# A change to a kernel

A Trainium2 kernel in raw Bass. Each change is traced through the code before it is run; then its result is given, and at the end why.

## The inputs

From the reference program:

~~~python
D_MODEL = 1024
BATCH = 1
SEQ = 512
DEPTH = 2
DEC_BATCH = 1
DEC_SEQ = 32
PAST_LEN = 128
CHUNK = 64
Q_BLOCK = 128
N_A_LAYERS = DEPTH // 2
N_B_LAYERS = DEPTH - N_A_LAYERS
SB_HEAD_DIM = 64
SB_HEADS = D_MODEL // SB_HEAD_DIM
SB_WIDTH = SB_HEADS * SB_HEAD_DIM
MLA_NOPE = 128
MLA_ROPE = 64
MLA_V = 128
MLA_QK = MLA_NOPE + MLA_ROPE
MLA_HEADS = D_MODEL // MLA_V
MLA_WIDTH = MLA_HEADS * MLA_V
KV_LORA = D_MODEL // 2
Q_LORA = D_MODEL // 2
ROPE_THETA = 10000.0
EPS = 1e-6
NEG_BIG = -1e30
kernel_name = "sb_mla_yoco_stream_step"
_drawn_inputs = setup_inputs
def setup_inputs(seed: int = 0) -> dict:
    key = jax.random.key(seed)
    ks = iter(jax.random.split(key, 32))
    def nrm(shape, scale=1.0):
        return jax.random.normal(next(ks), shape, jnp.float32) * scale
    def gain(shape):
        return 1.0 + 0.1 * nrm(shape)
    d = D_MODEL
    return {
        "x_prompt": nrm((BATCH, SEQ, d)),
        "x_sample": nrm((DEC_BATCH, DEC_SEQ, d)),
        "cache_sb_k": nrm((N_A_LAYERS, DEC_BATCH, PAST_LEN, SB_HEADS, SB_HEAD_DIM)),
        "cache_sb_v": nrm((N_A_LAYERS, DEC_BATCH, PAST_LEN, SB_HEADS, SB_HEAD_DIM)),
        "cache_mla_latent": nrm((DEC_BATCH, PAST_LEN, KV_LORA)),
        "cache_mla_kpe": nrm((DEC_BATCH, PAST_LEN, MLA_ROPE)),
        "g_pre_a": gain((N_A_LAYERS, d)),
        "w_in_a": nrm((N_A_LAYERS, d, 4 * SB_WIDTH), d ** -0.5),
        "g_q_a": gain((N_A_LAYERS, SB_HEAD_DIM)),
        "g_k_a": gain((N_A_LAYERS, SB_HEAD_DIM)),
        "w_o_a": nrm((N_A_LAYERS, SB_WIDTH, d), SB_WIDTH ** -0.5),
        "g_kv": gain((d,)),
        "w_kv_a": nrm((d, KV_LORA + MLA_ROPE), d ** -0.5),
        "g_kv_a": gain((KV_LORA,)),
        "g_kpe": gain((MLA_ROPE,)),
        "w_kv_b": nrm((KV_LORA, MLA_HEADS * (MLA_NOPE + MLA_V)), KV_LORA ** -0.5),
        "g_knope": gain((MLA_NOPE,)),
        "g_pre_b": gain((N_B_LAYERS, d)),
        "w_in_b": nrm((N_B_LAYERS, d, Q_LORA + MLA_WIDTH), d ** -0.5),
        "g_qa": gain((N_B_LAYERS, Q_LORA)),
        "w_q_b": nrm((N_B_LAYERS, Q_LORA, MLA_HEADS * MLA_QK), Q_LORA ** -0.5),
        "g_qn": gain((N_B_LAYERS, MLA_NOPE)),
        "g_qp": gain((N_B_LAYERS, MLA_ROPE)),
        "w_o_b": nrm((N_B_LAYERS, MLA_WIDTH, d), MLA_WIDTH ** -0.5),
        "g_final": gain((d,)),
    }
def setup_inputs(seed=0):
    import zlib
    import numpy as np
    out = dict(_drawn_inputs(seed))
    spreads = {}
    factors = {'g_q_a': 3.416, 'g_knope': 8.0, 'g_pre_b': 5.516, 'g_qa': 8.0, 'g_qn': 8.0, 'g_qp': 8.0}
    for name, (base, spread) in spreads.items():
        noise = np.random.default_rng([zlib.crc32(name.encode()), seed]).standard_normal(out[name].shape)
        drawn = base * np.exp(spread * noise) if base else spread * noise
        out[name] = __import__('jax').numpy.asarray(drawn.astype(out[name].dtype))
    for name, factor in factors.items():
        out[name] = (out[name] * factor).astype(out[name].dtype)
    return out
~~~

## The kernel

This version passes the check below. Parts that the changes do not touch are left out, as marked.

~~~python
from contextlib import ExitStack
import numpy as np
import concourse.bass as bass
from concourse import mybir
F32 = mybir.dt.float32
F32R = mybir.dt.float32r
BF16 = mybir.dt.bfloat16
ALU = mybir.AluOpType
ACT = mybir.ActivationFunctionType
AX = mybir.AxisListType
P = 128
D = 1024
KD = D // P
SEQ, SMP, PAST = 512, 32, 128
NT = SEQ // P
TT = NT + 1
TOK = SEQ + SMP
# ... lines 18 to 20 left out
HD = 64
# ... lines 22 to 25 left out
NH = 8
MP = NH // 2
NOPE, ROPE, VD = 128, 64, 128
# ... lines 29 to 32 left out
LT = TT + 1
KEYS = TOK + PAST
SKEY = SMP + PAST
EPS = 1e-6
BIG = -1e30
G_OA, G_LAT, G_KPE, G_QA, G_GATE, G_D, G_OB = NP, NP + 2, NP + 3, NP + 4, NP + 5, NP + 7, NP + 7 + MP
LA = 320
LB = KV + ROPE - LA
# ... lines 41 to 46 left out
UNIT_A = [None] + [(h, i) for i in reversed(range(NT)) for h in range(2)]
OA = 1 + NT
CA = NT + 2
# ... lines 50 to 72 stand in the diff
ORDER = [NT] + list(range(NT))
UNIT_D = [None] + [(h, i) for h in range(2) for i in reversed(range(NT))]
CHUNKS = [("B", NT)] + [(w, t) for t in range(NT) for w in "QK"] + [("K", TT)]
CD = len(CHUNKS)
CHUNK_D = {s: n for n, s in enumerate(CHUNKS)}
TURN = {"B": "Z", "Q": "X", "K": "Y"}
SQ, SK = NT + 1, NT + 1
def chunk(n):
    return CHUNKS[n]
# ... lines 82 to 88 stand in the diff
         ("S", 2), ("T", 1), turn(1), chunk(3), ("S", 3), ("T", 2), turn(2), ("W", 1), ("V", 1), chunk(4), ("S", 4),
         ("T", 3), chunk(5), turn(3), ("T", 4), ("W", 2), ("S", 5), ("V", 2), turn(4), chunk(6), ("T", 5), ("S", 6),
# ... lines 91 to 97 stand in the diff
FILL_D = []
for _j in range(CD):
    FILL_D.append(chunk(_j))
    if _j:
        FILL_D.append(("N", _j - 1))
    if _j > 2:
        FILL_D.append(turn(_j - 3))
    if _j in (2, 4, 6, 8):
        FILL_D.append(("V", _j // 2 - 1))
    if _j in (5, 7, 8, 9):
        FILL_D.append(("W", (5, 7, 8, 9).index(_j)))
FILL_D += [("N", CD - 1), turn(CD - 3), turn(CD - 2)]
LAST_D = [("P", TT),
          ("S", 0), ("R", 0), ("H", 0), ("S", 1), ("R", 1), ("H", 1), ("T", 0), ("S", 2), ("R", 2),
          ("E", 0), ("H", 2), ("T", 1), ("O", 0), ("S", 3), ("R", 3), ("E", 1), ("H", 3), ("T", 2), ("U", 0),
          ("S", 4), ("R", 4), ("E", 2), ("F", 0), ("H", 4), ("T", 3), ("S", 5), ("R", 5), ("E", 3),
# ... lines 114 to 119 stand in the diff
        return 0, 512
    if G_LAT <= g <= G_GATE + 1:
# ... lines 122 to 129 stand in the diff
    pos = np.zeros(TT * P, np.float32)
    pos[:SEQ] = np.arange(SEQ)
    pos[SEQ:TOK] = PAST + np.arange(SMP)
# ... lines 133 to 135 left out
def build(nc, a, out, scratch):
# ... lines 137 to 152 left out
    with ExitStack() as ctx:
        base = (nc.sbuf_base + 63) // 64 * 64
        arena = nc.sbuf_usable_end - base
        at = [0]
# ... lines 157 to 166 left out
        def alias(name, shape, off, dt=F32):
            return place(name, shape, dt, off)
        ident = keep("ident", [P, P])
# ... lines 170 to 172 left out
        g_qk = keep("g_qk", [P, 2, 2, HD])
# ... lines 174 to 176 left out
        g_kp = keep("g_kp", [P, ROPE])
# ... lines 178 to 180 left out
        cos_t = keep("cos_t", [P, TT, ROPE // 2])
        sin_t = keep("sin_t", [P, TT, ROPE])
        hs, o = alias("hs", [P, KD, SMP], o_rope)
        g_s, _ = alias("g_s", [P, 2, HD], o)
# ... lines 185 to 188 left out
        sq_pe = keep("sq_pe", [P, ROPE])
        o_pe = at[0]
# ... lines 191 to 196 stand in the diff
        row_ss = keep("row_ss", [P, 3, TT])
        row_ms = keep("row_ms", [P, 3, TT])
# ... lines 199 to 212 left out
        gt_f = alias("gt_f", [P, KD * TOK], o_gt)[0]
        x_in, _ = alias("x_in", [P, TT, D], o_gt)
# ... lines 215 to 218 left out
        smpn, o = alias("smpn", [P, 2, P], o)
# ... lines 220 to 224 left out
        vc, o = alias("vc", [P, 2, P], o)
        kct, o = alias("kct", [P, 2, SKEY], o)
        sgate, o = alias("sgate", [P, 2, TOK], o)
# ... lines 228 to 230 left out
        wts, o = alias("wts", [P, 2, 2 * SMP], o)
# ... lines 232 to 248 left out
        kpet, o_d = alias("kpet", [P, SKEY], o)
# ... lines 250 to 265 left out
        q2n, o = alias("q2n", [P, 2, 2, TOK], o_ht)
        q2s, o = alias("q2s", [P, 2, SMP], o)
        k2t, o = alias("k2t", [P, 2, 2, KEYS], o)
# ... lines 269 to 274 left out
        v2, o = alias("v2", [P, 2, 2, LT, P], o_d)
# ... lines 276 to 288 left out
        same = alias("same", [P, P], top - 512)[0]
# ... lines 290 to 292 left out
        bank = [ctx.enter_context(nc.psum_tensor(f"bank{b}", [P, 512], F32)) for b in range(8)]
        XTB = [(bank[4], bank[5]), (bank[2], bank[3])]
        LAB, QAB = [bank[2], bank[0], bank[1]], [bank[1], bank[0]]
        PRJ, SCR, TRB, OUT, XB = bank[0:2], bank[2:4], bank[4:6], bank[6], bank[7]
        def sem(name):
            return ctx.enter_context(nc.semaphore(name))
# ... lines 299 to 307 left out
        s_normed = sem("s_normed")
        s_kout = sem("s_kout")
# ... lines 310 to 315 stand in the diff
        s_x2sum = sem("s_x2sum")
        s_x2out = sem("s_x2out")
# ... lines 318 to 380 left out
        s_score2 = sem("s_score2")
        s_scaled = sem("s_scaled")
# ... lines 383 to 388 stand in the diff
        s_ysum = sem("s_ysum")
        s_row_ss = sem("s_row_ss")
# ... lines 391 to 401 left out
        s_same = sem("s_same")
# ... lines 403 to 438 left out
        def sample_gated(k):
            c = k * TOK + SEQ
            return gt_f[:, bass.ds(c, SMP)]
# ... lines 442 to 456 left out
        def _(sp):
# ... lines 458 to 485 left out
            def load_late(g, js=range(PIECES)):
# ... lines 487 to 500 left out
                elif g < G_OB + 2:
                    if g == G_OB:
                        sp.wait_ge(s_proj2, CD * (MP - 1) + 1)
                    load_cols(g, w_ob, (g - G_OB) * 512, 512)
            def cache_pair(q, par):
                sp.dma_start(kc[:, par, :], ck[:, bass.ds(q * P, P)]).then_inc(s_kcd[par], 16)
                sp.dma_start(vc[:, par, :], cv[:, bass.ds(q * P, P)]).then_inc(s_vcd[par], 16)
# ... lines 508 to 537 left out
            def outputs(q, par):
# ... lines 539 to 544 left out
                sp.dma_start(ko_s[:, cols], smpn[SMP:2 * SMP, par, :]).then_inc(s_sout[par], 16)
                sp.dma_start(vo_s[:, cols], smpn[2 * SMP:3 * SMP, par, :]).then_inc(s_sout[par], 16)
            def step(p, par):
# ... lines 548 to 552 left out
                if not (isinstance(p, int) and (p + 2 >= NP or p < 0)):
                    sp.wait_ge(s_av, OA * p + 1)
# ... lines 555 to 589 left out
            for h in range(2):
                sp.dma_start(kpe[:, TT, h * ROPE:(h + 1) * ROPE], a["cache_mla_kpe"][0]).then_inc(s_latc, 16)
            load_late(G_QA)
            for i, t in enumerate(ORDER):
# ... lines 594 to 599 left out
                sp.dma_start(ko_[0, r0:r0 + n, :], kpe[0:n, t, 0:ROPE]).then_inc(s_latout, 16)
            for g in range(G_GATE, G_OB + 1):
                load_late(g)
            sp.wait_ge(s_proj2, CD * MP)
            sp.dma_start(g_fin[:, :], a["g_final"].rearrange("(a n) -> a n", a=1).to_broadcast([P, D])).then_inc(s_gfin, 16)
# ... lines 605 to 610 left out
            sp.wait_ge(s_score2, UA * MP)
# ... lines 612 to 625 left out
        def _(pe):
# ... lines 627 to 635 left out
            def sample_k(k):
                for j in range(4):
                    mm = pe.matmul(XB[j * SMP:(j + 1) * SMP, 0:P], hs[:, k, :],
                                   raw[:, k * 512 + j * P:k * 512 + (j + 1) * P], start=(k == 0), stop=(k == KD - 1),
                                   skip_group_check=True)
# ... lines 641 to 682 left out
            def xpose_a(q, par, t):
                if t == NT:
                    pe.wait_ge(s_smp_n, q + 1)
                    pe.wait_ge(s_xev, XA * q + t)
                    pe.transpose(XB[:, 0:P], smpn[:, par, :], ident[:, :]).then_inc(s_xpose, 1)
# ... lines 688 to 698 left out
            def xpose_cache(q, par):
                pe.wait_ge(s_kcd[par], 8 * (q - par) + 16)
                pe.wait_ge(s_xev, XA * q + TT)
                pe.transpose(XB[:, 0:P], kc[:, par, :], ident[:, :]).then_inc(s_xpose, 1)
# ... lines 703 to 708 left out
            def score_a(p, par, k):
                i = NT - 1 - k
                pe.wait_ge(s_stay, UA * p + 2 * k + 1)
                for h in range(2):
                    u = 1 + 2 * k + h
                    r = slice(h * HD, (h + 1) * HD)
                    pe.matmul(SCR[(par + u) % 2][:, 0:(i + 1) * P], qkt[r, par, 0, i * P:(i + 1) * P],
                              qkt[r, par, 1, 0:(i + 1) * P], start=True, stop=True).then_inc(s_score, 1)
            def turn_a(p, par, u):
# ... lines 718 to 722 left out
                for j, o in enumerate(offs):
                    mm = pe.transpose(TRB[ub][:, j * P:(j + 1) * P], wgt[:, ub, o:o + P], ident[:, :])
                mm.then_inc(s_tr, 1)
            def out_a(p, par, o):
                if begun(OA * p + o):
                    pe.wait_ge(s_odone, OA * p + o)
# ... lines 729 to 741 stand in the diff
                    pe.wait_ge(s_act_c, CA * p + NT)
                for j in range(i + 1):
                    for h in range(2):
# ... lines 745 to 750 stand in the diff
                st = [acol(gt[m], k, t) for m in range(2)]
                mv = [wcol(G_OA + nh, m, k, 0, 512, 512) for m in range(2)]
# ... lines 753 to 763 left out
            def residual_sample(nh):
# ... lines 765 to 767 left out
                for k in range(KD):
                    if k % 2 == 0:
                        pe.wait_ge(s_raw[k // 2], raw_count(G_OA + nh))
                    for j in range(4):
                        mm = pe.matmul(bank[2][j * SMP:(j + 1) * SMP, nh * P:(nh + 1) * P], sample_gated(k),
                                       raw[:, k * 512 + j * P:k * 512 + (j + 1) * P], start=(k == 0), stop=(k == KD - 1),
                                       skip_group_check=True)
                mm.then_inc(s_res_smp, 1)
            def step_a(p, par, att=True, ahead=True):
                for what, n in START_A if not att else PE_A if ahead else PE_Z:
# ... lines 778 to 781 left out
                    elif what in AHEAD:
                        q, qpar = p + 1, 1 - par
                        if what == "C":
                            proj_a(q, qpar, n)
                            if not att and n + 3 < NT:
                                turn_x(n + 3)
                        elif what == "M" and not (isinstance(q, int) and q + 1 >= NP):
                            sample_a(q + 1, q, MX)
                        elif what == "G":
                            gate_a(q, qpar, n)
                        elif what == "X":
# ... lines 793 to 795 left out
                    elif att:
                        if what == "S":
                            score_s(p, par)
                        elif what == "D":
                            score_a(p, par, n)
                        elif what == "T":
# ... lines 802 to 807 stand in the diff
                pe.wait_ge(s_xn, i + 1)
                for j in range(2):
                    if begun(2 * (i - 2) + j + 1):
                        pe.wait_ge(s_xt_lo, 2 * (i - 2) + j + 1)
                    for k in range(KD // 2):
                        K = j * KD // 2 + k
                        mm = pe.transpose(XTB[i % 2][j][:, k * P:k * P + n], x_in[0:n, t, K * P:(K + 1) * P],
                                          ident[0:n, 0:n])
# ... lines 816 to 818 left out
            pe.transpose(XB[:, 0:3 * KD], g_rows[:, :], ident[0:3 * KD, 0:3 * KD]).then_inc(s_gcol_t, 1)
# ... lines 820 to 839 left out
            def turn_x2(i):
                t = ORDER[i]
                pe.wait_ge(s_xn, TT + i + 1)
                for j in range(2):
# ... lines 844 to 846 left out
                    if t == NT:
                        pe.transpose(b[:, 0:P], xn[:, NT, j * P:(j + 1) * P], ident[:, :]).then_inc(s_ct, 1)
# ... lines 849 to 862 left out
            for t in range(NT):
# ... lines 864 to 870 left out
                if t == 0:
                    pe.wait_ge(s_same, 8)
# ... lines 873 to 898 left out
            def lat_turn(i):
# ... lines 900 to 913 left out
                pe.transpose(bank[5][:, 0:P], kpe[:, t, :], ident[:, :]).then_inc(s_latx, 1)
# ... lines 915 to 1007 left out
            def turn_qk(q, what, t):
                c = CHUNK_D[{"Z": "B", "X": "Q", "Y": "K"}[what], t]
                if what == "Z":
# ... lines 1011 to 1015 left out
                    pe.transpose(XB[:, P:P + SMP], qn2[0:SMP, 1, P:2 * P], ident[0:SMP, 0:SMP]).then_inc(s_xp2, 1)
                    return
                if what == "X":
# ... lines 1019 to 1024 left out
                src, n = (qn2, 4) if what == "X" else (kn2, 2)
                for m in range(n):
                    mm = pe.transpose(XB[:, m * P:(m + 1) * P], src[:, t % 2, m * P:(m + 1) * P], ident[:, :])
                mm.then_inc(s_xp2, 1)
            def score_d(p, par, u):
                ub = (par + u) % 2
                if begun(UA * p + u - 1):
                    pe.wait_ge(s_expd, UA * p + u - 1)
                if u == 0:
                    pe.wait_ge(s_xev2, CD * (p + 1))
# ... lines 1035 to 1045 stand in the diff
                pe.matmul(b[:, 0:(i + 1) * P], q2n[:, par, h, i * P:(i + 1) * P], k2t[:, par, h, 0:(i + 1) * P],
                          start=True, stop=False)
                for key in (krh, krl):
                    pe.matmul(b[:, 0:(i + 1) * P], qr[par][:, h, i * P:(i + 1) * P], key[:, 0:(i + 1) * P],
                              start=False, stop=key is krl)
                pe.matmul(b[:, i * P:(i + 1) * P], ident_b[:, :], chunk_mask[:, :], start=False, stop=True,
                          skip_group_check=True).then_inc(s_score2, 1)
            def turn_d(p, par, u):
# ... lines 1054 to 1058 left out
                for j, o in enumerate(offs):
                    mm = pe.transpose(TRB[ub][:, j * P:(j + 1) * P], prob[:, ub, o:o + P], ident[:, :])
                mm.then_inc(s_tr2, 1)
            def out_d(p, par, o):
                if begun(3 * p + o):
                    pe.wait_ge(s_od2, 3 * p + o)
                pe.wait_ge(s_wtev2, UA * p + (1 if o == 0 else 1 + NT * o))
                if o == 0:
                    pe.wait_ge(s_act2, CD * (p + 1))
# ... lines 1068 to 1080 stand in the diff
                    pe.wait_ge(s_go_hi, k + 1)
                    pe.wait_ge(s_go_lo, k + 1)
                if t == 0 and nh == 0:
                    piece(G_OB)(k)
                if t == 0 and nh == 0 and k == 0:
                    pe.wait_ge(s_act2, CD * MP)
                    pe.wait_ge(s_dve2, CD * MP)
# ... lines 1088 to 1093 left out
            def last_sample(nh):
                for j in range(PIECES):
                    pe.wait_ge(s_raw[j], raw_count(G_OB + nh))
                pe.wait_ge(s_xev2, CD * MP)
                pe.wait_ge(s_od2, 3 * (MP - 1) + 1)
                for k in range(KD):
                    for j in range(4):
                        mm = pe.matmul(XB[j * SMP:(j + 1) * SMP, nh * P:(nh + 1) * P], sg[:, k, SEQ:TOK],
                                       raw[:, k * 512 + j * P:k * 512 + (j + 1) * P], start=(k == 0), stop=(k == KD - 1),
                                       skip_group_check=True)
                mm.then_inc(s_ys_prod, 1)
            def step_d(p, par, att=True, ahead=True):
                for what, n in order_d(p, PE_D):
# ... lines 1107 to 1117 left out
                    elif att:
                        if what == "P":
                            turn_qk(p, "Y", n)
                        elif what in "EF":
                            last_product("EF".index(what), 0, n)
                        elif what == "U":
                            last_sample(0)
                        elif what == "S":
                            score_d(p, par, n)
                        elif what == "T":
# ... lines 1128 to 1133 stand in the diff
            pe.wait_ge(s_dve_c, CA * NP + 2 * NH)
            for p in range(MP):
                step_d(p, p % 2, ahead=p + 1 < MP)
            pe.wait_ge(s_expd, UA * MP)
# ... lines 1138 to 1147 left out
            for t in range(NT):
# ... lines 1149 to 1152 left out
                if t == 0:
                    pe.wait_ge(s_same, 8)
# ... lines 1155 to 1187 left out
        def _(act):
            def split_piece(g, j, slot, cols):
                n = cols // PIECES
                act.wait_ge(s_raw[j], raw_count(g))
                if gain_row(g):
                    for hi, _, w, scale in row_tiles(g, j, slot, cols):
                        last = nc.scalar.activation(hi, w, ACT.Copy, scale=scale)
                    last.then_inc(s_hi, 1)
# ... lines 1196 to 1204 left out
            def square_x(t):
                n = P if t < NT else SMP
                act.wait_ge(s_x_in[t], 16)
                if begun(XSEQ.index(t)):
                    act.wait_ge(s_row_ss, XSEQ.index(t))
# ... lines 1210 to 1234 left out
            def chunk_a(q, par, c):
# ... lines 1236 to 1243 left out
                if c == 0:
                    if begun(OA * (q - 1)):
                        act.wait_ge(s_av, OA * (q - 1))
# ... lines 1247 to 1255 left out
            def sample_a(g, par):
# ... lines 1257 to 1259 left out
                if begun(OA * (g - 2) + 1):
                    act.wait_ge(s_av, OA * (g - 2) + 1)
# ... lines 1262 to 1265 left out
                nc.scalar.activation(smpn[2 * SMP:P, par, :], XB[2 * SMP:P, 0:P], ACT.Copy).then_inc(s_smp_e, 1)
            def xev_a(q, par, t):
                act.wait_ge(s_xpose, XA * q + t + 1)
                if t == NT:
# ... lines 1270 to 1276 left out
                    nc.scalar.activation(sgate[:, par, SEQ:TOK], XB[:, 3 * SMP:P], ACT.Copy).then_inc(s_xev, 1)
# ... lines 1278 to 1291 left out
            def wtev_a(p, par, u):
                ub = (par + u) % 2
                act.wait_ge(s_tr, UA * p + u + 1)
                if u == 0:
                    if begun(OA * (p - 1) + 1):
                        act.wait_ge(s_av, OA * (p - 1) + 1)
# ... lines 1298 to 1302 left out
                if h == 0:
                    used = OA * p + NT - i - 1 - (1 if i >= 2 else 0)
                    if begun(used):
                        act.wait_ge(s_av, used)
# ... lines 1307 to 1459 left out
            def chunk_d(q, par, what, t):
# ... lines 1461 to 1465 left out
                if what == "B":
# ... lines 1467 to 1469 left out
                    for h in range(2):
                        r = slice(P + h * ROPE, P + (h + 1) * ROPE)
                        last = nc.scalar.activation(sqd[0:SMP, r], b[0:SMP, r], ACT.Square,
                                                    accum_out=ssq[0:SMP, c % 2, 2 + h:3 + h])
                    last.then_inc(s_act2, 1)
# ... lines 1475 to 1481 left out
                if t == 0:
                    if begun(3 * (q - 1)):
                        act.wait_ge(s_av2, 3 * (q - 1))
                nc.scalar.activation(v2[:, par, :, t, :], kv[:, :, 1, :], ACT.Copy).then_inc(s_act2, 1)
            def xev_d(q, par, what, t):
                c = CHUNK_D[{"Z": "B", "X": "Q", "Y": "K"}[what], t]
                act.wait_ge(s_xp2, CD * q + c + 1)
                if what == "Z":
# ... lines 1490 to 1492 left out
                    nc.scalar.activation(q2s[:, par, :], XB[:, P:P + SMP], ACT.Copy).then_inc(s_xev2, 1)
# ... lines 1494 to 1516 left out
            def wtev_d(p, par, u):
                ub = (par + u) % 2
                act.wait_ge(s_tr2, UA * p + u + 1)
                if u == 0:
                    if begun(3 * p - 2):
                        act.wait_ge(s_av2, 3 * p - 2)
# ... lines 1523 to 1527 left out
                if i == NT - 1:
                    if begun(3 * p + 2 * h):
                        act.wait_ge(s_av2, 3 * p + 2 * h)
# ... lines 1531 to 1535 left out
            def step_d(p, par, att=True, ahead=True):
                for what, n in order_d(p, ACT_D):
# ... lines 1538 to 1552 left out
                    elif att:
# ... lines 1554 to 1557 left out
                        elif what == "H":
                            act.wait_ge(s_proj2, CD * MP)
                            act.wait_ge(s_od2, 3 * (MP - 1) + (2 if n == KD - 2 else 0))
# ... lines 1561 to 1567 left out
            act.wait_ge(s_od2, 3 * MP)
# ... lines 1569 to 1590 left out
        def _(pool):
# ... lines 1592 to 1613 left out
            nc.gpsimd.memset(ident[:, :], 0.0).then_inc(s_pad, 1)
# ... lines 1615 to 1617 left out
            nc.gpsimd.memset(ht[0][:, KD * TOK:FLAT].bitcast(F32), 0.0).then_inc(s_pad, 1)
            nc.gpsimd.memset(ht[1][:, KD * TOK:FLAT].bitcast(F32), 0.0).then_inc(s_pad, 1)
            nc.gpsimd.memset(wgt[:, :, :], 0.0).then_inc(s_pad, 1)
            nc.gpsimd.memset(qs[:, :, :], 0.0).then_inc(s_pad, 1)
            nc.gpsimd.memset(smpn[:, :, :], 0.0).then_inc(s_pad, 1)
# ... lines 1623 to 1627 left out
            nc.gpsimd.tensor_copy(ident_b[:, :], ident[:, :]).then_inc(s_masks, 1)
# ... lines 1629 to 1641 left out
            nc.gpsimd.memset(chunk_mask[0:HD, HD:P], BIG).then_inc(s_masks, 1)
# ... lines 1643 to 1671 left out
            nc.gpsimd.memset(same[:, :], 0.0).then_inc(s_same, 1)
            for i in range(7):
                pool.wait_ge(s_same, i + 1)
                nc.gpsimd.affine_select(out=same[:, :], in_=same[:, :], compare_op=ALU.not_equal, fill=1.0,
                                        base=(i - 3) * SMP, pattern=[[-1, P]], channel_multiplier=1).then_inc(s_same, 1)
# ... lines 1677 to 1706 left out
            nc.gpsimd.memset(prob[:, 0, 0:SKEY], 0.0).then_inc(s_zeros_d, 1)
# ... lines 1708 to 1747 left out
        def _(dve):
            v = nc.vector
            def norm_x(t):
                n = P if t < NT else SMP
                dve.wait_ge(s_row_r, XSEQ.index(t) + 1)
# ... lines 1753 to 1768 left out
            def split_piece(g, j, slot, cols):
# ... lines 1770 to 1772 left out
                if gain_row(g):
                    for hi, lo, w, scale in row_tiles(g, j, slot, cols):
                        last = v.scalar_tensor_tensor(out=lo, in0=w, scalar=scale, in1=hi.bitcast(F32), op0=ALU.mult,
                                                      op1=ALU.subtract)
                    last.then_inc(s_lo, 1)
# ... lines 1778 to 1800 left out
            v.tensor_scalar(g_qk[:, 0, :, :], g_qk[:, 0, :, :], HD ** -0.5, None, ALU.mult).then_inc(s_gscale, 1)
            v.tensor_scalar(g_q[:, :], g_q[:, :], QK ** -0.5, None, ALU.mult).then_inc(s_gscale, 1)
            v.tensor_scalar(g_s[0:SMP, :, :], g_s[0:SMP, :, :], HD ** -0.5, None, ALU.mult).then_inc(s_gscale, 1)
# ... lines 1804 to 1808 left out
            def sums_a(q, par, c):
# ... lines 1810 to 1816 left out
                v.tensor_scalar(msq[:, sl, :], ssq[:, sl, :], 1.0 / HD, EPS, ALU.mult, ALU.add).then_inc(s_mean, 1)
            def scale_a(q, par, c):
# ... lines 1819 to 1828 left out
                v.tensor_tensor(both.rearrange("p (a d) -> p a d", a=4),
                                b[:, 0:2 * P].rearrange("p (a d) -> p a d", a=4),
                                rstd[:, sl, :].unsqueeze(2).to_broadcast([P, 4, HD]), ALU.mult).then_inc(s_dve_c, 1)
# ... lines 1832 to 1839 left out
            def gate_sample(q, par):
                dve.wait_ge(s_xev, XA * q + TT)
                v.tensor_tensor(sgate[:, par, SEQ:TOK], sgate[:, par, SEQ:TOK], sigm_s[:, :], ALU.mult).then_inc(s_sgs, 1)
            def sample_sums(g):
# ... lines 1844 to 1848 left out
                v.tensor_scalar(msq_s[r, :], ssq_s[r, :], 1.0 / HD, EPS, ALU.mult, ALU.add).then_inc(s_smp_ms, 1)
            def sample_norm(g, par):
# ... lines 1851 to 1856 left out
                for h in range(2):
                    last = v.scalar_tensor_tensor(out=smpn[r, par, h * HD:(h + 1) * HD], in0=smpr[r, h * HD:(h + 1) * HD],
                                                  scalar=rstd_s[r, h:h + 1], in1=g_s[r, h, :], op0=ALU.mult, op1=ALU.mult)
                last.then_inc(s_smp_n, 1)
            def weight_a(p, par, u):
                ub = (par + u) % 2
                dve.wait_ge(s_stay, UA * p + u + 1)
                r, n = (2 * SMP, SKEY) if u == 0 else (P, (UNIT_A[u][1] + 1) * P)
# ... lines 1865 to 1868 left out
                dve.wait_ge(s_left, UA * p + u + 1)
                if begun(UA * p + u - 1):
# ... lines 1871 to 1876 stand in the diff
                    if begun(p):
                        dve.wait_ge(s_ghi, p)
                    if begun(p):
# ... lines 1880 to 1886 stand in the diff
                v.tensor_tensor(gated[:, c], OUT[:, c], sgate[:, par, c], ALU.mult).then_inc(s_odone, 1)
            def step_a(p, par, att=True, ahead=True):
                for what, n in START_A if not att else DVE_A if ahead else DVE_Z:
                    if what == "C" and ahead:
                        if not att and n + 3 < NT:
                            x_lo(n + 3)
                        if not att and n == 0:
                            sample_sums(0)
                        sums_a(p + 1, 1 - par, n)
                    elif what == "N" and ahead:
                        scale_a(p + 1, 1 - par, n)
                        if not att and n == 0:
                            sample_norm(0, 0)
                    elif what == "M" and ahead and not (isinstance(p, int) and p + 2 >= NP):
                        sample_sums(p + 2)
                    elif what == "V" and ahead and not (isinstance(p, int) and p + 2 >= NP):
                        sample_norm(p + 2, par)
                    elif what == "G" and ahead:
                        gate_a(p + 1, 1 - par, n)
                    elif what == "E" and ahead:
                        gate_sample(p + 1, 1 - par)
                    elif what == "W":
# ... lines 1909 to 1912 left out
                    elif what == "H" and att:
                        out_lo(p)
                    elif what == "S" and att:
                        weight_a(p, par, 0)
                    elif what == "D" and att:
                        weight_a(p, par, 1 + 2 * n)
# ... lines 1919 to 1924 stand in the diff
            with dve.Fori(0, 2) as i:
                step_a(2 * i + 1, 1)
# ... lines 1927 to 1930 left out
            def add_x(t, nh):
                c = slice(nh * 512, (nh + 1) * 512)
# ... lines 1933 to 2057 left out
            def sums_d(q, par, what, t):
# ... lines 2059 to 2069 left out
                if what == "Q":
# ... lines 2071 to 2073 left out
                    v.tensor_reduce(ssq[:, sl, 2:4], by_head[:, :, NOPE:QK], AX.X, ALU.add).then_inc(s_sum2, 1)
# ... lines 2075 to 2083 left out
            def sample_norm_d(q, par, sl, b):
# ... lines 2085 to 2088 left out
                for h in range(2):
                    last = v.scalar_tensor_tensor(out=pe_tmp2[r, 0, h * ROPE:(h + 1) * ROPE],
# ... lines 2091 to 2093 left out
                last.then_inc(s_rope2, 1)
                v.scalar_tensor_tensor(out=qn2[:, 1, 0:P], in0=b[:, 0:P], scalar=rstd[:, sl, 0:1], in1=g_heads[:, :],
                                       op0=ALU.mult, op1=ALU.mult)
                for h in range(2):
                    last = v.tensor_copy(v2[r, par, h, NT, :], b[(h + 1) * SMP:(h + 2) * SMP, P:2 * P])
                last.then_inc(s_dve2, 1)
# ... lines 2100 to 2105 left out
                v.tensor_tensor(pe_tmp2[r, 2, :].rearrange("p (h s d) -> p h s d", h=2, s=2), swapped,
                                sin_t[r, NT, :].rearrange("p (s d) -> p s d", s=2).unsqueeze(1)
                                .to_broadcast([SMP, 2, 2, ROPE // 2]), ALU.mult).then_inc(s_rope2, 1)
                dve.wait_ge(s_rope2, n3 + 3)
                v.tensor_tensor(qn2[r, 1, P:2 * P], pe_tmp2[r, 1, :], pe_tmp2[r, 2, :], ALU.add).then_inc(s_nrm2, 1)
            def norm_d(q, par, what, t):
# ... lines 2112 to 2124 left out
                if what == "K":
                    for h in range(2):
                        last = v.scalar_tensor_tensor(out=kn2[:, t % 2, h * NOPE:(h + 1) * NOPE],
                                                      in0=b[:, h * 256:h * 256 + NOPE], scalar=rstd[:, sl, h:h + 1],
                                                      in1=g_kn[:, :], op0=ALU.mult, op1=ALU.mult)
                    last.then_inc(s_dve2, 1)
# ... lines 2131 to 2137 left out
                for h in range(2):
                    last = v.scalar_tensor_tensor(out=pe_tmp2[:, 0, h * ROPE:(h + 1) * ROPE],
                                                  in0=b[:, h * QK + NOPE:(h + 1) * QK], scalar=rstd[:, sl, 2 + h:3 + h],
                                                  in1=g_q[:, NOPE:QK], op0=ALU.mult, op1=ALU.mult)
                last.then_inc(s_rope2, 1)
                for h in range(2):
                    last = v.scalar_tensor_tensor(out=qn2[:, t % 2, h * NOPE:(h + 1) * NOPE],
                                                  in0=b[:, h * QK:h * QK + NOPE], scalar=rstd[:, sl, h:h + 1],
                                                  in1=g_q[:, 0:NOPE], op0=ALU.mult, op1=ALU.mult)
                last.then_inc(s_dve2, 1)
# ... lines 2148 to 2153 left out
                v.tensor_tensor(pe_tmp2[:, 2, :].rearrange("p (h s d) -> p h s d", h=2, s=2), swapped,
                                sin_t[:, t, :].rearrange("p (s d) -> p s d", s=2).unsqueeze(1)
                                .to_broadcast([P, 2, 2, ROPE // 2]), ALU.mult).then_inc(s_rope2, 1)
                dve.wait_ge(s_rope2, n3 + 3)
                v.tensor_tensor(pe_tmp2[:, 0, :], pe_tmp2[:, 1, :], pe_tmp2[:, 2, :], ALU.add).then_inc(s_nrm2, 1)
            def rows_d(par, u):
                ub = (par + u) % 2
                return (ub, 2 * SMP, SKEY) if u == 0 else (ub, P, (UNIT_D[u][1] + 1) * P)
            def max_d(p, par, u):
                ub, r, n = rows_d(par, u)
                dve.wait_ge(s_score2, UA * p + u + 1)
                v.tensor_reduce(neg_max[0:r, ub:ub + 1], SCR[ub][0:r, 0:n], AX.X, ALU.max,
                                negate=True).then_inc(s_negmax, 1)
            def scale_d(p, par, u):
                ub, r, n = rows_d(par, u)
                dve.wait_ge(s_expd, UA * p + u + 1)
                v.reciprocal(p_inv[0:r, ub:ub + 1], p_sum[0:r, ub:ub + 1]).then_inc(s_inv, 1)
# ... lines 2171 to 2181 stand in the diff
                v.tensor_tensor(head, OUT[:, 0:SEQ], head, ALU.mult).then_inc(s_od2, 1)
            def gated_lo(K):
                c = slice(K * SEQ, (K + 1) * SEQ)
# ... lines 2185 to 2191 stand in the diff
                            sem, count = last_reader_d(p)
                            dve.wait_ge(sem, count)
                        split_piece(g, n, g % 2, COLS[g])
                    elif what in "BQK" and ahead:
                        sums_d(p + 1, 1 - par, what, n)
                    elif what == "N" and ahead:
                        norm_d(p + 1, 1 - par, *CHUNKS[n])
                    elif what == "S" and att:
                        max_d(p, par, n)
                    elif what == "R" and att:
                        scale_d(p, par, n)
                    elif what == "H":
# ... lines 2204 to 2209 stand in the diff
                step_d(p, p % 2, ahead=p + 1 < MP)
            gated_lo(KD - 1)
            for j in range(1, PIECES):
                split_piece(G_OB + 1, j, (G_OB + 1) % 2, COLS[G_OB + 1])
            def add_y(t, nh):
                c = slice(nh * 512, (nh + 1) * 512)
                dve.wait_ge(s_yprod, 2 * NT + NT * nh + t + 1)
                v.tensor_tensor(x2e[:, t, c], bank[t][:, :], x2e[:, t, c], ALU.add).then_inc(s_ysum, 1)
            def scale_y(t, nh):
                c = slice(nh * 512, (nh + 1) * 512)
# ... lines 2220 to 2240 left out
            v.tensor_scalar(smp_ms[:, :], XB[:, 2 * P:2 * P + 1], 1.0 / D, EPS, ALU.mult, ALU.add).then_inc(s_ys_ms, 1)
            norm_y(0)
            dve.wait_ge(s_ys_r, 1)
            for nh in range(2):
                last = v.scalar_tensor_tensor(out=ys[:, nh, :], in0=ys[:, nh, :], scalar=smp_r[:, 0:1],
                                              in1=g_ys[:, nh, :], op0=ALU.mult, op1=ALU.mult)
            last.then_inc(s_ys_n, 1)
# ... lines 2248 to 2268 left out
~~~

## The check

Each version is built for the chip and then run in the instruction-level simulator with its race detector on. The run must end, and the outputs must be finite and agree with the reference within bounds. A version can fail by a data race, a semaphore race, a deadlock, NaN or inf, wrong values, a read of memory that it has not written, or a refusal by the build. The simulator fills memory that was never written with NaN and refuses most reads of bytes that still belong to an earlier tile.

## Change 1, to the kernel above

~~~diff
--- before.py
+++ after.py
@@ -50,23 +50,23 @@
 XA = TT + 1
 XSEQ = [NT] + list(range(NT))
 PE_A = [("C", 0), ("S", 0), ("C", 1), ("D", 0), ("X", 0), ("C", 2), ("X", 1), ("T", 0), ("D", 1), ("T", 1), ("O", 0),
-        ("C", 3), ("T", 2), ("M", 0), ("D", 2), ("O", 1), ("T", 3), ("X", 2), ("T", 4), ("D", 3), ("X", 3), ("G", 0),
+        ("C", 3), ("F", 0), ("T", 2), ("M", 0), ("D", 2), ("O", 1), ("T", 3), ("X", 2), ("T", 4), ("D", 3), ("X", 3), ("G", 0),
         ("X", 4), ("T", 5), ("T", 6), ("O", 2), ("Z", 0), ("T", 7), ("T", 8), ("O", 3), ("G", 1), ("O", 4)]
 ACT_A = [("W", 0), ("C", 0), ("W", 1), ("S", 0), ("C", 1), ("X", 0), ("W", 2), ("D", 0), ("T", 0), ("X", 1), ("C", 2),
          ("D", 1), ("T", 1), ("T", 2), ("C", 3), ("M", 0), ("D", 2), ("X", 2), ("T", 3), ("X", 3), ("D", 3), ("T", 4),
          ("G", 0), ("X", 4), ("T", 5), ("T", 6), ("T", 7), ("T", 8), ("W", 3), ("G", 1), ("Z", 0), ("H", 0)]
-DVE_A = [("C", 0), ("N", 0), ("C", 1), ("S", 0), ("N", 1), ("D", 0), ("O", 0), ("C", 2), ("W", 0), ("D", 1), ("C", 3),
-         ("N", 2), ("M", 0), ("N", 3), ("O", 1), ("D", 2), ("D", 3), ("O", 2), ("G", 0), ("O", 3), ("E", 0), ("W", 1), ("V", 0),
+DVE_A = [("C", 0), ("N", 0), ("C", 1), ("S", 0), ("N", 1), ("D", 0), ("F", 0), ("C", 2), ("W", 0), ("D", 1), ("C", 3),
+         ("O", 0), ("N", 2), ("M", 0), ("N", 3), ("O", 1), ("D", 2), ("D", 3), ("O", 2), ("G", 0), ("O", 3), ("E", 0), ("W", 1), ("V", 0),
          ("W", 2), ("W", 3), ("G", 1), ("O", 4), ("H", 0)]
 START_A = [("C", 0), ("N", 0), ("C", 1), ("N", 1), ("W", 0), ("X", 0), ("C", 2), ("N", 2), ("W", 1), ("X", 1), ("C", 3),
            ("N", 3), ("W", 2), ("M", 0), ("X", 2), ("G", 0), ("X", 3), ("W", 3), ("V", 0), ("X", 4), ("G", 1), ("Z", 0), ("E", 0)]
-PE_Z = [("S", 0), ("D", 0), ("R", 0), ("D", 1), ("T", 0), ("R", 1), ("T", 1), ("O", 0), ("R", 2), ("T", 2), ("D", 2),
+PE_Z = [("S", 0), ("D", 0), ("R", 0), ("D", 1), ("T", 0), ("R", 1), ("T", 1), ("O", 0), ("R", 2), ("F", 0), ("T", 2), ("D", 2),
         ("R", 3), ("O", 1), ("T", 3), ("R", 4), ("T", 4), ("D", 3), ("R", 5), ("O", 2), ("T", 5), ("R", 6), ("T", 6),
         ("R", 7), ("O", 3), ("R", 8), ("T", 7), ("R", 9), ("T", 8), ("R", 10), ("O", 4)]
 PE_Z += [("J", 0)] + [("R", r) for r in range(11, 3 * (KD - 1))]
 ACT_Z = [("S", 0), ("D", 0), ("T", 0), ("D", 1), ("T", 1), ("T", 2), ("D", 2), ("T", 3), ("T", 4), ("D", 3), ("T", 5),
          ("T", 6), ("T", 7), ("T", 8), ("H", 0), ("W", 0), ("W", 1)]
-DVE_Z = [("S", 0), ("D", 0), ("D", 1), ("O", 0), ("D", 2), ("O", 1), ("D", 3), ("O", 2), ("O", 3), ("O", 4), ("H", 0),
+DVE_Z = [("S", 0), ("D", 0), ("D", 1), ("F", 0), ("O", 0), ("D", 2), ("O", 1), ("D", 3), ("O", 2), ("O", 3), ("O", 4), ("H", 0),
          ("W", 0), ("W", 1)]
 RES_BANK = [0, 1, 7, 3, 0, 1, 3, 1]
 RES_FREE = {NT: 1, NT + 1: 2, NT + 2: 4, NT + 3: 6}
@@ -82,7 +82,7 @@
 def turn(n):
     return TURN[CHUNKS[n][0]], CHUNKS[n][1]
 PE_D = [chunk(0), ("P", TT), chunk(1), ("S", 0), ("S", 1), turn(0), chunk(2), ("T", 0), ("S", 2),
-        ("T", 1), turn(1), chunk(3), ("O", 0), ("S", 3), ("T", 2), turn(2), chunk(4), ("S", 4), ("T", 3),
+        ("T", 1), turn(1), chunk(3), ("O", 0), ("S", 3), ("T", 2), turn(2), ("A", 0), chunk(4), ("S", 4), ("T", 3),
         chunk(5), turn(3), ("T", 4), ("S", 5), ("O", 1), turn(4), chunk(6), ("S", 6), ("T", 5), turn(5), chunk(7), ("S", 7),
         ("T", 6), turn(6), ("S", 8), chunk(8), ("T", 7), ("T", 8), turn(7), chunk(9), turn(8), ("O", 2)]
 ACT_D = [chunk(0), ("P", TT), chunk(1), ("S", 0), turn(0), ("S", 1), chunk(2), ("T", 0), ("V", 0), ("W", 0),
@@ -91,7 +91,7 @@
          turn(5), chunk(7), ("T", 6), ("S", 7), turn(6), ("S", 8), ("W", 3), ("V", 3), chunk(8), ("T", 7), ("T", 8),
          turn(7), chunk(9), turn(8)]
 DVE_D = [chunk(0), ("N", 0), ("S", 0), chunk(1), ("R", 0), ("S", 1), ("N", 1), ("R", 1), chunk(2), ("S", 2), ("N", 2),
-         ("W", 0), ("R", 2), chunk(3), ("O", 0), ("S", 3), ("N", 3), ("R", 3), chunk(4), ("S", 4), ("N", 4), ("R", 4),
+         ("W", 0), ("R", 2), chunk(3), ("A", 0), ("S", 3), ("N", 3), ("R", 3), ("O", 0), chunk(4), ("S", 4), ("N", 4), ("R", 4),
          ("W", 1), chunk(5), ("S", 5), ("N", 5), ("R", 5), ("O", 1), ("W", 2), chunk(6), ("S", 6), ("N", 6), ("R", 6),
          chunk(7), ("S", 7), ("S", 8), ("N", 7), ("R", 7), ("R", 8), chunk(8), ("N", 8), ("W", 3), chunk(9), ("N", 9),
          ("O", 2)]
@@ -114,6 +114,9 @@
           ("F", 1), ("H", 5), ("T", 4), ("S", 6), ("R", 6), ("O", 1), ("E", 4), ("T", 5), ("S", 7),
           ("R", 7), ("E", 5), ("F", 2), ("T", 6), ("S", 8), ("R", 8), ("F", 3), ("T", 7), ("H", 6), ("F", 4),
           ("F", 5), ("T", 8), ("W", 0), ("E", 6), ("F", 6), ("O", 2)]
+LAST_V = [w if w != ("O", 0) else ("A", 0) for w in LAST_D]
+LAST_V.insert(LAST_V.index(("H", 3)), ("O", 0))
+LAST_D.insert(LAST_D.index(("H", 3)), ("A", 0))
 MX = sum(w == "X" for w, _ in PE_A[:PE_A.index(("M", 0))])
 def gain_row(g):
     if not isinstance(g, int) or g < NP:
@@ -122,8 +125,8 @@
         return (1, LA) if g == G_LAT else (1, LB) if g == G_KPE else (2, 512)
     return None
 AHEAD = {"C", "M", "G", "X", "Z", "Q", "K", "Y", "N", "B", "V"}
-def order_d(p, step):
-    return FILL_D if p < 0 else step if p + 1 < MP else LAST_D
+def order_d(p, step, last=LAST_D):
+    return FILL_D if p < 0 else step if p + 1 < MP else last
 def rope_tables():
     half = ROPE // 2
     inv = np.float32(10000.0) ** (-np.arange(half, dtype=np.float32) / np.float32(half))
@@ -191,6 +194,7 @@
         pe_tmp = keep("pe_tmp", [P, 3, ROPE])
         g_heads = alias("g_heads", [P, NOPE], o_pe + 4 * ROPE)[0]
         wts2 = alias("wts2", [P, 2, 2 * SMP], o_pe - 4 * ROPE)[0]
+        parts2 = alias("parts2", [P, VD], o_pe - 4 * ROPE)[0]
         ssq = keep("ssq", [P, 2, 4])
         msq = keep("msq", [P, 2, 4])
         rstd = keep("rstd", [P, 2, 4])
@@ -310,6 +314,8 @@
         s_act_c = sem("s_act_c")
         s_vout = [sem(f"s_vout{i}") for i in range(2)]
         s_av = sem("s_av")
+        s_av_parts = sem("s_av_parts")
+        s_av_copy = sem("s_av_copy")
         s_glo = sem("s_glo")
         s_x2d = [sem(f"s_x2d{i}") for i in range(TT)]
         s_rows_g = sem("s_rows_g")
@@ -383,6 +389,8 @@
         s_wtev2 = sem("s_wtev2")
         s_tr2 = sem("s_tr2")
         s_av2 = sem("s_av2")
+        s_av2_parts = sem("s_av2_parts")
+        s_av2_copy = sem("s_av2_copy")
         s_zeros_e = sem("s_zeros_e")
         s_go_hi = sem("s_go_hi")
         s_go_lo = sem("s_go_lo")
@@ -729,13 +737,14 @@
                 pe.wait_ge(s_wtev, UA * p + 2 * o + 1)
                 if o == 0:
                     pe.wait_ge(s_vcd[par], 8 * (p - par) + 16)
+                    own = slice(2 * SMP, 3 * SMP)
                     for h in range(2):
-                        r = slice(h * HD, (h + 1) * HD)
-                        c = slice(h * SMP, (h + 1) * SMP)
-                        pe.matmul(OUT[r, 0:SMP], vc[:, par, r], wts[:, 0, c], start=True, stop=False)
-                        mm = pe.matmul(OUT[r, 0:SMP], smpn[2 * SMP:3 * SMP, par, r], wts[2 * SMP:3 * SMP, 1, c],
-                                       start=False, stop=True)
-                    mm.then_inc(s_av, 1)
+                        r, c = slice(h * HD, (h + 1) * HD), slice(h * SMP, (h + 1) * SMP)
+                        pe.matmul(OUT[2 * h * SMP:(2 * h + 1) * SMP, 0:HD], wts[:, 0, c], vc[:, par, r],
+                                  start=True, stop=True, skip_group_check=True)
+                        mm = pe.matmul(OUT[(2 * h + 1) * SMP:(2 * h + 2) * SMP, 0:HD], wts[own, 1, c], smpn[own, par, r],
+                                       start=True, stop=True, skip_group_check=True)
+                    mm.then_inc(s_av_parts, 1)
                     return
                 i = NT - o
                 if o == 1:
@@ -745,6 +754,14 @@
                         r = slice(h * HD, (h + 1) * HD)
                         mm = pe.matmul(OUT[r, i * P:(i + 1) * P], vtok[:, par, j, r], wt[:, i % 2, j, h, :],
                                        start=(j == 0), stop=(j == i))
+                mm.then_inc(s_av, 1)
+            def fold_a(p, par):
+                pe.wait_ge(s_av_copy, p + 1)
+                for j in range(2):
+                    for h in range(2):
+                        g = slice((2 * h + j) * SMP, (2 * h + j + 1) * SMP)
+                        mm = pe.matmul(OUT[h * HD:(h + 1) * HD, HD:HD + SMP], wts[g, 0, :], ident[g, g],
+                                       start=(j == 0), stop=(j == 1), skip_group_check=True)
                 mm.then_inc(s_av, 1)
             def residual_k(n, k):
                 t, nh = n % NT, n // NT
@@ -802,6 +819,8 @@
                             turn_a(p, par, n)
                         elif what == "O":
                             out_a(p, par, n)
+                        elif what == "F":
+                            fold_a(p, par)
             def turn_x(t):
                 n = P if t < NT else SMP
                 i = XSEQ.index(t)
@@ -1035,11 +1054,12 @@
                 b = SCR[ub]
                 if u == 0:
                     for h in range(2):
-                        r, o = slice(h * ROPE, (h + 1) * ROPE), slice(h * SMP, (h + 1) * SMP)
-                        pe.matmul(b[o, 0:SKEY], q2n[:, par, h, SEQ:TOK], k2t[:, par, h, SEQ:KEYS],
-                                  start=True, stop=False)
-                        mm = pe.matmul(b[o, 0:SKEY], q2s[r, par, :], kpet[r, :],
-                                       start=False, stop=True)
+                        pe.matmul(b[h * SMP:(h + 1) * SMP, 0:SKEY], q2n[:, par, h, SEQ:TOK], k2t[:, par, h, SEQ:KEYS],
+                                  start=True, stop=False, skip_group_check=True)
+                    for h in range(2):
+                        r = slice(h * ROPE, (h + 1) * ROPE)
+                        mm = pe.matmul(b[h * SMP:(h + 1) * SMP, 0:SKEY], q2s[r, par, :], kpet[r, :],
+                                       start=False, stop=True, skip_group_check=True)
                     mm.then_inc(s_score2, 1)
                     return
                 h, i = UNIT_D[u]
@@ -1068,13 +1088,23 @@
                     pe.wait_ge(s_dve2, CD * p + 1)
                     for h in range(2):
                         c = slice(h * SMP, (h + 1) * SMP)
-                        pe.matmul(OUT[:, c], v2[0:SMP, par, h, NT, :], wts2[0:SMP, 0, c], start=True, stop=False)
-                        mm = pe.matmul(OUT[:, c], v2[:, par, h, TT, :], wts2[:, 1, c], start=False, stop=True)
-                    mm.then_inc(s_av2, 1)
+                        pe.matmul(OUT[2 * h * SMP:(2 * h + 1) * SMP, 0:VD], wts2[0:SMP, 0, c], v2[0:SMP, par, h, NT, :],
+                                  start=True, stop=True, skip_group_check=True)
+                        mm = pe.matmul(OUT[(2 * h + 1) * SMP:(2 * h + 2) * SMP, 0:VD], wts2[:, 1, c], v2[:, par, h, TT, :],
+                                       start=True, stop=True, skip_group_check=True)
+                    mm.then_inc(s_av2_parts, 1)
                     return
                 for j in range(NT):
                     mm = pe.matmul(OUT[:, j * P:SEQ], v2[:, par, o - 1, j, :], wt2[:, j, j * P:SEQ],
                                    start=(j == 0), stop=(j == NT - 1))
+                mm.then_inc(s_av2, 1)
+            def fold_d(p):
+                pe.wait_ge(s_av2_copy, p + 1)
+                if p == 0:
+                    pe.wait_ge(s_same, 8)
+                for h in range(2):
+                    r, c = slice(2 * h * SMP, (2 * h + 2) * SMP), slice(VD + h * SMP, VD + (h + 1) * SMP)
+                    mm = pe.matmul(OUT[:, c], parts2[r, :], same[r, 0:SMP], start=True, stop=True)
                 mm.then_inc(s_av2, 1)
             def last_product(t, nh, k):
                 if nh == 0:
@@ -1128,6 +1158,8 @@
                             turn_d(p, par, n)
                         elif what == "O":
                             out_d(p, par, n)
+                        elif what == "A":
+                            fold_d(p)
             step_d(-1, 1, att=False)
             pe.wait_ge(s_zeros_d, 1)
             pe.wait_ge(s_masks, 7)
@@ -1871,6 +1903,9 @@
                     dve.wait_ge(s_tr, UA * p + u - 1)
                 v.tensor_tensor(wgt[0:r, ub, 0:n], left[0:r, ub, SEQ - n + 1:SEQ + 1], left[0:r, ub, SEQ - n:SEQ],
                                 ALU.subtract).then_inc(s_wgt, 1)
+            def parts_a(p):
+                dve.wait_ge(s_av_parts, p + 1)
+                v.tensor_scalar(wts[:, 0, :], OUT[:, 0:HD], 1.0, None, ALU.mult).then_inc(s_av_copy, 1)
             def gate_out(p, par, o):
                 dve.wait_ge(s_av, OA * p + o + 1)
                 if o == 0:
@@ -1880,7 +1915,7 @@
                         dve.wait_ge(s_glo, p)
                 if o == 0:
                     dve.wait_ge(s_sgs, p + 1)
-                    v.tensor_tensor(sample_gated(p), OUT[:, 0:SMP], sgate[:, par, SEQ:TOK],
+                    v.tensor_tensor(sample_gated(p), OUT[:, HD:HD + SMP], sgate[:, par, SEQ:TOK],
                                     ALU.mult).then_inc(s_odone, 1)
                     return
                 c = slice((NT - o) * P, (NT - o + 1) * P)
@@ -1919,6 +1954,8 @@
                         weight_a(p, par, 2 + 2 * n)
                     elif what == "O" and att:
                         gate_out(p, par, n)
+                    elif what == "F" and att:
+                        parts_a(p)
             step_a(-1, 1, att=False)
             dve.wait_ge(s_masks, 6)
             step_a(0, 0)
@@ -2171,11 +2208,14 @@
                 dve.wait_ge(s_inv, UA * p + u + 1)
                 v.tensor_scalar(prob[0:r, ub, 0:n], prob[0:r, ub, 0:n], p_inv[0:r, ub:ub + 1], None,
                                 ALU.mult).then_inc(s_scaled, 1)
+            def parts_d(p):
+                dve.wait_ge(s_av2_parts, p + 1)
+                v.tensor_scalar(parts2[:, :], OUT[:, 0:VD], 1.0, None, ALU.mult).then_inc(s_av2_copy, 1)
             def gate_out_d(p, o):
                 dve.wait_ge(s_av2, 3 * p + o + 1)
                 if o == 0:
                     heads = sg[:, 2 * p:2 * p + 2, SEQ:TOK]
-                    v.tensor_tensor(heads, OUT[:, 0:2 * SMP].rearrange("p (h c) -> p h c", h=2), heads,
+                    v.tensor_tensor(heads, OUT[:, VD:VD + 2 * SMP].rearrange("p (h c) -> p h c", h=2), heads,
                                     ALU.mult).then_inc(s_od2, 1)
                     return
                 head = sg[:, 2 * p + o - 1, 0:SEQ]
@@ -2185,7 +2225,7 @@
                 dve.wait_ge(s_go_hi, K + 1)
                 v.tensor_tensor(glo[:, c], sg[:, K, 0:SEQ], ghi[:, c].bitcast(F32), ALU.subtract).then_inc(s_go_lo, 1)
             def step_d(p, par, att=True, ahead=True):
-                for what, n in order_d(p, DVE_D):
+                for what, n in order_d(p, DVE_D, LAST_V):
                     if what == "W":
                         g = p + G_D + 2
                         if n == 0:
@@ -2204,6 +2244,8 @@
                         gated_lo(n)
                     elif what == "O" and att:
                         gate_out_d(p, n)
+                    elif what == "A" and att:
+                        parts_d(p)
             dve.wait_ge(s_lo, PIECES * (G_D + 1))
             step_d(-1, 1, att=False)
             for p in range(MP):
~~~

### Trace

1. Inventory, in diff order.
- PE_A, DVE_A, PE_Z and DVE_Z gain ("F", 0). In DVE_A the gate ("O", 0) moves behind ("C", 3).
- PE_D and DVE_D gain ("A", 0). LAST_V is new, LAST_D gains ("A", 0), and `order_d` takes a `last` argument.
- `parts2` is [P, 128] at the offset of `wts2`. New semaphores are s_av_parts, s_av_copy, s_av2_parts and s_av2_copy.
- `out_a` o == 0 swaps its operands and writes four 32-row parts to OUT[:, 0:64]. `fold_a` sums them into OUT[:, 64:96].
- `score_d` u == 0 splits its loop, in bank SCR[ub].
- `out_d` o == 0 writes four parts to OUT[:, 0:128]. `fold_d` writes OUT[:, 128:192] through `same`.
- `parts_a` copies OUT to wts[:, 0, :], and `parts_d` copies OUT to `parts2`. Both gates read the shifted columns.

2. Are the `out_a` shapes and values right? For h = 0, wts[:, 0, 0:32] is the stationary operand (K = 128, M = 32) and vc[:, par, 0:64] is moving, giving OUT[0:32, 0:64], queries by channels. The own part goes to 32:64. For h = 1 they go to 64:96 and 96:128. All 128 partitions are written, each quadrant with its own start. `fold_a` takes g = 0:32 and 32:64 for head 0, and 64:96 and 96:128 for head 1. wts[g, 0, :] transposed times ident[g, g] is 64 channels by 32 queries at partitions h*64. The order j = 0 for both heads, then j = 1, starts quadrants 0-1 and 2-3 once each before adding. The values are right, and the gate reads columns 64:96, where they land.

3. Is wts overwritten early? `parts_a` waits `s_av_parts >= p + 1`, which the last part matmul increments. The TensorE page of the Trainium skill says matmuls complete in program order, so all four reads are finished. ACT's next write of wts waits `s_av >= OA * (p - 1) + 1`, which `fold_a` now supplies after its own reads. s_av still rises five times per pair. This is ordered.

4. Can OUT be touched by PE and DVE together? PE `fold_a` waits for s_av_copy. The gate waits for s_av. `out_a` with o = 1 waits `s_odone >= OA * p + 1`. The accesses alternate, so the bank is handed over cleanly.

5. Order in the ahead step. PE_A runs ("T",0), ("D",1), ("T",1), ("O",0), ("C",3), ("F",0), ("T",2). DVE_A runs ("D",0), ("F",0), ("C",2), ("W",0), ("D",1), ("C",3), ("O",0). What does DVE ("D",0) need? `weight_a` with u = 1 and 2 waits s_tr for 9p + 0 and 9p + 1 (UA = 9, the length of UNIT_A). Unit 2 needs only ("T",0), issued before PE ("O",0). DVE ("F",0) then needs the parts, and PE gets its copy. DVE ("D",1) comes after its ("F",0), so its demand for ("T",2) is met once PE passes ("F",0). On the printed waits, no loop here.

6. Order in the last pair, p = 7, where `PE_A if ahead else PE_Z` and `DVE_A if ahead else DVE_Z` choose the Z lists. PE_Z: ("S",0), ("D",0), ("R",0), ("D",1), ("T",0), ("R",1), ("T",1), ("O",0), ("R",2), ("F",0), ("T",2). DVE_Z: ("S",0), ("D",0), ("D",1), ("F",0), ("O",0). Here DVE ("D",1) stands before ("F",0), unlike DVE_A. Does ("D",1) need something behind PE's ("F",0)?

7. `weight_a(p, par, 1 + 2 * n)` and `weight_a(p, par, 2 + 2 * n)` with n = 1 are u = 3 and u = 4. Each executes `dve.wait_ge(s_tr, UA * p + u - 1)`.
- u = 3: s_tr >= 63 + 2 = 65.
- u = 4: s_tr >= 63 + 3 = 66. Its slot (par + 4) % 2 is that of u = 2, so it must wait for the transpose of unit 2.

`turn_a` ends with `mm.then_inc(s_tr, 1)`, once per unit. After seven pairs s_tr is 63. In PE_Z, ("T",0) gives 64 and ("T",1) gives 65. The increment to 66 is ("T",2), queued behind ("F",0).

8. Can PE pass ("F",0)? `fold_a` begins with `pe.wait_ge(s_av_copy, p + 1)`, that is >= 8. The only increment is in `parts_a`, once per pair, so it stands at 7. The eighth is DVE's ("F",0), queued behind ("D",1). DVE waits for s_tr = 66 from PE, and PE waits for s_av_copy = 8 from DVE. Each queue is in program order and no other printed instruction increments either semaphore. Previously PE had no wait on DVE's OUT reader between ("O",0) and ("T",2), so s_tr reached 66 freely. The added wait closes the cycle.

9. Does `begun` drop the wait? It guards counts that have not started. Here the count is 66, with p a plain integer far into the run, so the wait stands.

10. Phase D, briefly. PE_D has ("O",0), ("S",3), ("T",2), turn(2), ("A",0). DVE_D has ("N",2), ("R",2) and chunk(3) before ("A",0), so ("T",2) and turn(2) have their inputs. In the last pair, PE ("E",1), queued ahead of ("A",0), needs DVE ("H",1), which precedes DVE ("A",0). `parts2` covers wts2's 128 floats exactly, and DVE writes it after s_av2_parts. `score_d` u == 0 starts quadrants 0 and 1 separately, so splitting its loop clears no partial sum.

11. Row tiles. `fold_d` issues rows 0:64 then 64:128 into all partitions of OUT, with nothing between. `fold_a` issues 32-row groups, two for each head into that head's 64 partitions of OUT, with no wait between them. The PSUM page of the Trainium skill warns that TensorE writes from different row tiles to one bank and quadrant can collide. Whether these overlap in the check does not follow from the printed lines. This stays a possible bank conflict, and `fold_a` would meet it from pair 0 on.

12. Weighing. Operands and values of the fold agree, and wts and OUT are handed over in order. The row-tile adjacency is a possible fault. The cycle in the last A pair is independent of timing: PE at ("F",0) wants s_av_copy = 8, while DVE inside ("D",1) wants s_tr = 66. The forecast is a hang there, before the residual products finish and before phase D begins.

Verdict before the run: it deadlocks (chance of passing: 3 in 100).

### Result

The version failed with a data race.

~~~text
PsumBankConflict: PSUM bank conflict (core 0): PE WRITE(bank6) and the earlier PE WRITE(bank6) both use PSUM bank 6, partitions 0-31, and nothing orders them: the earlier instruction is PE instruction #375 and engine PE is only synchronized with PE instructions through #350. PSUM collision: two Tensor Engine matmuls from different row tiles (stationary operands at SBUF partitions 0 and 32, tiling mode 32x64) write the same PSUM bank quadrant (partitions 0-63 and 0-63) without ordering. The PE array runs different row tiles of one tiling mode concurrently; on trn2 this is NRT error 1004 (PSUM_COLLISION) at 4 or more fp32 columns per matmul and silently wrong sums at 1-2 columns.
Prior Instruction I-1251 :  PE Matmult wait:S[s_av_copy]>=1 out=[dt.float32@bank6_set+64:[[512, 64], [1, 32]]] in=[dt.float32@ident_49_set:[[128, 32], [1, 32]], dt.float32@wts_108_set:[[128, 32], [1, 64]]] start_tensor_calc=True stop_tensor_calc=False tile_size=(32, 64) tile_position=(0, 0) 
Current Instruction I-1253 :  PE Matmult out=[dt.float32@bank6_set+64:[[512, 64], [1, 32]]] in=[dt.float32@ident_49_set+4128:[[128, 32], [1, 32]], dt.float32@wts_108_set+4096:[[128, 32], [1, 64]]] start_tensor_calc=False stop_tensor_calc=True tile_size=(32, 64) tile_position=(32, 0) 
~~~

## Trying a fix

Step 11 found it: I-1251 and I-1253 are `fold_a`'s j = 0 and j = 1 for head 0, row tiles 0 and 32, both into bank6 partitions 0-63. `fold_d` repeats the slip with row tiles 0 and 64. Steps 6 to 8's cycle in `DVE_Z` needs mending too.

~~~diff
--- before.py
+++ after.py
@@ -67,5 +67,5 @@
 ACT_Z = [("S", 0), ("D", 0), ("T", 0), ("D", 1), ("T", 1), ("T", 2), ("D", 2), ("T", 3), ("T", 4), ("D", 3), ("T", 5),
          ("T", 6), ("T", 7), ("T", 8), ("H", 0), ("W", 0), ("W", 1)]
-DVE_Z = [("S", 0), ("D", 0), ("D", 1), ("F", 0), ("O", 0), ("D", 2), ("O", 1), ("D", 3), ("O", 2), ("O", 3), ("O", 4), ("H", 0),
+DVE_Z = [("S", 0), ("D", 0), ("F", 0), ("D", 1), ("O", 0), ("D", 2), ("O", 1), ("D", 3), ("O", 2), ("O", 3), ("O", 4), ("H", 0),
          ("W", 0), ("W", 1)]
 RES_BANK = [0, 1, 7, 3, 0, 1, 3, 1]
@@ -760,6 +760,7 @@
                 for j in range(2):
                     for h in range(2):
+                        r = slice(h * HD, (h + 1) * HD)
                         g = slice((2 * h + j) * SMP, (2 * h + j + 1) * SMP)
-                        mm = pe.matmul(OUT[h * HD:(h + 1) * HD, HD:HD + SMP], wts[g, 0, :], ident[g, g],
+                        mm = pe.matmul(OUT[r, HD:HD + SMP], wts[r, 0, :], ident[r, g],
                                        start=(j == 0), stop=(j == 1), skip_group_check=True)
                 mm.then_inc(s_av, 1)
@@ -1101,9 +1102,9 @@
             def fold_d(p):
                 pe.wait_ge(s_av2_copy, p + 1)
-                if p == 0:
-                    pe.wait_ge(s_same, 8)
                 for h in range(2):
-                    r, c = slice(2 * h * SMP, (2 * h + 2) * SMP), slice(VD + h * SMP, VD + (h + 1) * SMP)
-                    mm = pe.matmul(OUT[:, c], parts2[r, :], same[r, 0:SMP], start=True, stop=True)
+                    c = slice(VD + h * SMP, VD + (h + 1) * SMP)
+                    for j in range(2):
+                        g = slice((2 * h + j) * SMP, (2 * h + j + 1) * SMP)
+                        mm = pe.matmul(OUT[:, c], parts2[:, :], ident[:, g], start=(j == 0), stop=(j == 1))
                 mm.then_inc(s_av2, 1)
             def last_product(t, nh, k):
~~~

In `fold_a` both addends of a head now use its one 64-row tile; the heads write different quadrants. In `fold_d` all four products use 128 rows. The identity columns select the same parts, so sums and counts stay. `DVE_Z` now copies before it needs ("T", 2). Remaining risk: order or values in left-out ACT or Pool lines, and phase D, which has not run yet. Chance of passing: 83 in 100.

The patched version passed the check.

The pass confirms the folds' values and that every queue reaches its end; the patched version was not run on a chip. The patch cures the fault: no fold puts two row tiles into one quadrant. It gives up the order of the last pair, where DVE now waits for the parts before ("D", 1), and the narrow tiles. The hunks for `fold_d` and `DVE_Z` were not tested alone. The printed lines show no further place.

## Why change 1 failed

Two TensorE writes from different row tiles of one mode into one bank and quadrant need a wait or an explicit drain between them. The TensorE page of the Trainium skill has such matmuls running concurrently, and its PSUM page says that the writes raise error 1004 at 4 or more fp32 columns. Before the change the sample products of `out_a` and `out_d` alternated between 128 and 32 rows, two tiling modes, and their 32-row products all used one row tile per function, so no two row tiles of one mode met there. A chip would be harmed too.

The last pair has its own rule: two in-order queues must not each wait for an increment queued behind the other's wait.

The trace in hindsight. Step 11 held the fault and left it undecided: "Whether these overlap in the check does not follow from the printed lines." The slices, the shared output rows and the missing wait are all printed, and the cited warning covers exactly this. Step 4's alternation holds for PE against DVE, the only pair that it asks about; it does not cover two PE writes. Step 12 then ranked a last-pair hang above a fault that step 11 itself placed "from pair 0 on".

The cycle of steps 6 to 8 recounts correctly, but the failing run never got that far and no run shows it. The patched version removes it by placing ("F", 0) before ("D", 1) in `DVE_Z`. Step 10's word that splitting the `score_d` loop clears no partial sum holds: the two heads start different quadrants.

To carry over. When a matmul is cut into slices of the contraction rows, compare the start partitions of all stationary operands that have no wait between them, adjacent or not, and their output bank and quadrants. Different row tiles of one tiling mode into one quadrant of one bank need a wait or an explicit drain between them, PE queue order being no protection. The patch needs none, because it gives the products that share a quadrant the same rows. Rank faults by where execution meets them first.
